# A change to a kernel

A Trainium2 kernel in raw Bass. Each change is traced through the code before it is run; then its result is given, and at the end why.

## The inputs

From the reference program:

~~~python
D_MODEL = 1024
BATCH = 1
SEQ = 512
DEPTH = 4
CHUNK = 64
N_META = 16
N_MIXERS = 3
N_POOL_LAYERS = (DEPTH + 2) // 3
N_DIFF_LAYERS = (DEPTH + 1) // 3
N_CONV_LAYERS = DEPTH // 3
POOL_WINDOWS = (2, 4, 8, 16)
POOL_GROUP = D_MODEL // len(POOL_WINDOWS)
DA_HEADS = 8
DA_HEAD_DIM = D_MODEL // (2 * DA_HEADS)
Q_BLOCK = 128
REL_BUCKETS = 32
REL_MAX_DIST = 128
CONV_WIDTH = 31
FFN_HIDDEN = ((8 * D_MODEL + 3 * 256 - 1) // (3 * 256)) * 256
RMS_EPS = 1e-6
LN_EPS = 1e-5
SUBLN_EPS = 1e-5
kernel_name = 'hybrid_pool_diffattn_conformer_trunk'
_drawn_inputs = setup_inputs
def setup_inputs(seed: int = 0) -> dict:
    key = jax.random.key(seed)
    ks = jax.random.split(key, 32)
    D, F = D_MODEL, FFN_HIDDEN
    return {
        'x': _normal(ks[0], (BATCH, SEQ, D), 1.0),
        'meta_tokens': _normal(ks[1], (N_META, D), 1.0),
        'norm_mix_g': 1.0 + _normal(ks[2], (DEPTH, D), 0.05),
        'norm_ffn_g': 1.0 + _normal(ks[3], (DEPTH, D), 0.05),
        'final_norm_g': 1.0 + _normal(ks[4], (D,), 0.05),
        'rel_bias_table': _normal(ks[5], (REL_BUCKETS, DA_HEADS), 0.5),
        'pool_w': _normal(ks[6], (N_POOL_LAYERS, len(POOL_WINDOWS), POOL_GROUP, POOL_GROUP), POOL_GROUP ** -0.5),
        'pool_b': _normal(ks[7], (N_POOL_LAYERS, D), 0.02),
        'pool_scale': 0.5 + _normal(ks[8], (N_POOL_LAYERS, D), 0.05),
        'attn_w_qkv': _normal(ks[9], (N_DIFF_LAYERS, D, 3 * D), D ** -0.5),
        'attn_w_o': _normal(ks[10], (N_DIFF_LAYERS, D, D), D ** -0.5),
        'attn_lambda_q1': _normal(ks[11], (N_DIFF_LAYERS, DA_HEAD_DIM), 0.1),
        'attn_lambda_k1': _normal(ks[12], (N_DIFF_LAYERS, DA_HEAD_DIM), 0.1),
        'attn_lambda_q2': _normal(ks[13], (N_DIFF_LAYERS, DA_HEAD_DIM), 0.1),
        'attn_lambda_k2': _normal(ks[14], (N_DIFF_LAYERS, DA_HEAD_DIM), 0.1),
        'attn_subln_g': 1.0 + _normal(ks[15], (N_DIFF_LAYERS, 2 * DA_HEAD_DIM), 0.05),
        'conv_w_in': _normal(ks[16], (N_CONV_LAYERS, D, 2 * D), D ** -0.5),
        'conv_b_in': _normal(ks[17], (N_CONV_LAYERS, 2 * D), 0.02),
        'conv_dw_w': _normal(ks[18], (N_CONV_LAYERS, CONV_WIDTH, D), CONV_WIDTH ** -0.5),
        'conv_dw_b': _normal(ks[19], (N_CONV_LAYERS, D), 0.02),
        'conv_ln_g': 1.0 + _normal(ks[20], (N_CONV_LAYERS, D), 0.05),
        'conv_ln_b': _normal(ks[21], (N_CONV_LAYERS, D), 0.02),
        'conv_w_out': _normal(ks[22], (N_CONV_LAYERS, D, D), D ** -0.5),
        'conv_b_out': _normal(ks[23], (N_CONV_LAYERS, D), 0.02),
        'ffn_w_gate': _normal(ks[24], (DEPTH, D, F), D ** -0.5),
        'ffn_w_up': _normal(ks[25], (DEPTH, D, F), D ** -0.5),
        'ffn_w_down': _normal(ks[26], (DEPTH, F, D), F ** -0.5),
    }
def setup_inputs(seed=0):
    import zlib
    import numpy as np
    out = dict(_drawn_inputs(seed))
    spreads = {}
    factors = {'conv_b_in': 6.062, 'conv_dw_b': 3.624, 'conv_ln_b': 6.416, 'conv_b_out': 4.35}
    for name, (base, spread) in spreads.items():
        noise = np.random.default_rng([zlib.crc32(name.encode()), seed]).standard_normal(out[name].shape)
        drawn = base * np.exp(spread * noise) if base else spread * noise
        out[name] = __import__('jax').numpy.asarray(drawn.astype(out[name].dtype))
    for name, factor in factors.items():
        out[name] = (out[name] * factor).astype(out[name].dtype)
    return out
~~~

## The kernel

This version passes the check below. Parts that the changes do not touch are left out, as marked.

~~~python
import math
from contextlib import ExitStack
import numpy as np
import concourse.bass as bass
from concourse import mybir
F32 = mybir.dt.float32
F32R = mybir.dt.float32r
I32 = mybir.dt.int32
ALU = mybir.AluOpType
ACT = mybir.ActivationFunctionType
ds = bass.ds
P = 128
D = 1024
SEQ = 512
META = 16
TOK = META + SEQ
HALF = TOK // 2
NB = D // P
PAIRS = NB // 2
NF = 2816 // P
# ... lines 21 to 30 left out
CUT = 2 * P
# ... lines 32 to 34 left out
TILE_STARTS = (0, P, OVER, OVER + P, TOK - LAST)
# ... lines 36 to 42 left out
QT = SEQ // P
RMS_EPS, LN_EPS, SUBLN_EPS = 1e-6, 1e-5, 1e-5
LAM_INIT = 0.8 - 0.6 * math.exp(-0.3 * 1)
SLOT = 1024
SLOTS = 4
HEAD_F = 4
MID_PARTS = 3
LAST_PAIRS = 3
FFN_PAIRS = 2 * MID_PARTS + LAST_PAIRS
LAST_F = 2 * LAST_PAIRS
PRODUCTS = 7
SUB = SLOT // 2
# ... lines 55 to 60 left out
REL_N = P - REL0
REL_PITCH = 656
BIAS0 = META + 3 * P
# ... lines 64 to 74 stand in the diff
    half, exact = BUCKETS // 2, BUCKETS // 4
    n = abs(rel)
    if n >= exact:
# ... lines 78 to 89 left out
def plan():
    cols, first = [], {}
    def phase(name, sizes):
        first[name] = len(cols)
        cols.extend(sizes)
        assert len(cols) % SLOTS == 0
    for layer in range(4):
        if layer in (0, 3):
            phase(f"pool{layer}", [512] * 4)
        if layer == 1:
            phase("attn", [1024, 1024, 512, 512] * HEADS)
            phase("attn_out", [1024] * NB)
        if layer == 2:
            phase("conv_in", [1024] * (2 * NB))
# ... lines 104 to 110 stand in the diff
class Placer:
    def __init__(self, nc, offset, end):
        self.nc, self.offset, self.end = nc, offset, end
    def __call__(self, name, shape, dt=F32):
        tensor = self.nc.alloc_sbuf_tensor_at(name, shape, dt, offset=self.offset)
        self.offset += -(-4 * int(np.prod(shape[1:])) // 32) * 32
        assert self.offset <= self.end, (name, self.offset - self.end)
        return tensor
class Memory:
    def __init__(self, nc, ctx):
        words = nc.sbuf_bytes_remaining // 4 - 16
        base = -(-nc.sbuf_base // 32) * 32
        end = nc.sbuf_base + 4 * words
# ... lines 124 to 130 stand in the diff
        self.w_hi = new("w_hi", [P, SLOTS, SLOT], F32R)
        self.w_lo = new("w_lo", [P, SLOTS, SLOT], F32R)
        self.ident = new("ident", [P, P])
        self.ones = new("ones", [P, P])
        self.vec = new("vec", [P, NB * ROWS])
        self.rstd = new("rstd", [P, TOK])
        self.sumsq = new("sumsq", [P, TOK])
        self.square = new("square", [P, TOK])
# ... lines 139 to 144 stand in the diff
        self.sub_gain = self.lam_s[:, 5:6]
        self.pool_bs = new("pool_bs", [P, 2, NB])
        keep = new.offset
        new = Placer(nc, keep, end)
        self.z_hi = new("z_hi", [P, TILES, D], F32R)
        z_lo_at = new.offset
# ... lines 151 to 157 left out
        self.vec_rows = new("vec_rows", [ROWS, D])
        self.x_rows = new("x_rows", [P, TILES, D])
        new = Placer(nc, z_lo_at, z_lo_at + 4 * TILES * D)
        self.bands_raw = new("bands_raw", [P, 4, LOW0])
        new = Placer(nc, keep, z_lo_at)
        self.row_squares = new("row_squares", [P, TILES, D])
# ... lines 164 to 170 stand in the diff
        self.silu = new("silu", [P, TOK])
        self.up = new("up", [P, TOK])
        self.hid = new("hid", [P, TOK])
        new = Placer(nc, keep + 4 * 4 * TOK, keep + 4 * 8 * TOK)
        self.x_low = new("x_low", [P, 4 * TOK])
        new = Placer(nc, keep + 4 * 12 * TOK, keep + 4 * 16 * TOK)
        self.x_high = new("x_high", [P, 4 * TOK])
        new = Placer(nc, mix_at, end)
        self.gate4 = new("gate4", [P, 4, HALF])
        self.up4 = new("up4", [P, 4, HALF])
        new = Placer(nc, keep, end)
# ... lines 182 to 214 left out
        new = Placer(nc, keep, end)
# ... lines 216 to 228 left out
        conv_at = new.offset
        self.cv_hi = new("cv_hi", [P, NB * TOK], F32R)
        self.cv_lo = new("cv_lo", [P, NB * TOK], F32R)
# ... lines 232 to 240 stand in the diff
        self.lam_in = sem("lam_in")
        self.table_in = sem("table_in")
        self.rel_once_out = sem("rel_once_out")
# ... lines 244 to 246 left out
        self.out_done = sem("out_done")
# ... lines 248 to 255 left out
        self.hi_ready = sem("hi_ready")
        self.lo_ready = sem("lo_ready")
        self.tile_used = sem("tile_used")
        self.h_ready = sem("h_ready")
# ... lines 260 to 263 left out
        self.rstd_ready = sem("rstd_ready")
# ... lines 265 to 278 left out
        self.tok_ready = sem("tok_ready")
# ... lines 280 to 316 left out
        self.cv_sums = sem("cv_sums")
        self.cv_centred = sem("cv_centred")
        self.cv_scaled = sem("cv_scaled")
# ... lines 320 to 327 stand in the diff
        self.part_read = sem("part_read")
        self.sums_ready = sem("sums_ready")
        self.op_hi = sem("op_hi")
        self.op_lo = sem("op_lo")
        self.products = sem("products")
        self.snaps = sem("snaps")
        self.c22_ready = sem("c22_ready")
        self.c11_ready = sem("c11_ready")
        self.c21_ready = sem("c21_ready")
# ... lines 337 to 339 left out
        self.mixed = sem("mixed")
# ... lines 341 to 364 left out
def trunk(nc, a, out):
    cols, first = plan()
    tiles = len(cols)
    ctx = ExitStack()
    with ctx:
# ... lines 370 to 372 left out
        raw_in = [ctx.enter_context(nc.semaphore(f"raw_in{i}")) for i in range(SLOTS)]
        ps = ctx.enter_context(nc.psum_tensor("ps", [P, 8, 512], F32))
# ... lines 375 to 388 left out
        def raw_of(kind, c0, c1):
            at = 2 * SLOT * (kind == "up")
# ... lines 391 to 400 left out
        def pair_of(layer, q):
            return FFN_PAIRS * layer + q
# ... lines 403 to 408 left out
        def _(sp):
# ... lines 410 to 425 left out
            def load(off, i, per, src, at_col, width):
                slot = off % SLOTS
                sp.dma_start(m.w_raw[:, slot, at_col:at_col + width].rearrange("p (k c) -> p k c", k=src.shape[1]),
                             src).then_inc(raw_in[slot], 16)
# ... lines 430 to 432 left out
            def columns(w, rows0, n_rows, c):
                return w[rows0:rows0 + n_rows, ds(c, P)].rearrange("(k p) c -> p k c", p=P)
# ... lines 435 to 444 left out
            def load_out(name, w, split, per_round):
                t0 = first[name]
                per = per_round * len(split)
                with sp.Fori(0, NB // per_round) as i:
                    for c in range(per):
                        k0, n = sum(split[:c % len(split)]), split[c % len(split)]
# ... lines 451 to 453 left out
            def load_ffn(layer):
                wg, wu, wd = (a[name][layer] for name in ("ffn_w_gate", "ffn_w_up", "ffn_w_down"))
                part0, down0 = first[f"part{layer}"], first[f"down{layer}"]
                def load_product_pair(i, q):
                    f0 = HEAD_F + 2 * q
                    for slot, (w, f) in enumerate(((wg, f0 + 1), (wg, f0), (wu, f0 + 1), (wu, f0))):
                        if q in (0, 2 * MID_PARTS):
                            sp.wait_ge(s.lo_ready, i * 4 + (part0 + 2 * q + slot + 1))
                        else:
                            sp.wait_ge(s.op_lo, i * 12 + 3 * (2 * pair_of(layer, q) - 1 + slot // 2))
                        load(slot, 0, 4, columns(w, 0, D, i * (4 * P) + f * P), 0, SLOT)
                def load_part(i, j):
                    for c in range(4):
                        if j == 0:
                            free(part0 + c, 0, 4)
                        else:
                            sp.wait_ge(s.op_lo, i * 12 + 3 * (2 * pair_of(layer, 2 * j) - 1 + c // 2))
                        rows = wd[0:4 * P, :] if j == 0 else wd[ds(i * (4 * P) + 4 * j * P, 4 * P), :]
                        load(c, 0, 4, rows[:, c * 2 * P:(c + 1) * 2 * P].rearrange("(k p) c -> p k c", p=P), 0, SLOT)
                load_pairs(f"up{layer}", wg, wu, HEAD_F)
                load_part(0, 0)
                with sp.Fori(0, MID_PARTS) as i:
                    load_product_pair(i, 0)
                    load_product_pair(i, 1)
# ... lines 478 to 489 stand in the diff
            with nc.allow_non_contiguous_dma(reason="256 values, once"):
                sp.dma_start(m.table[:, :], a["rel_bias_table"].rearrange("b h -> h b")).then_inc(s.table_in, 16)
# ... lines 492 to 494 left out
            with sp.Fori(0, HEADS) as i:
                for c, (k0, n, c0) in enumerate(((0, 8, 0), (0, 8, D), (0, 4, 2 * D), (4, 4, 2 * D))):
                    free(t0 + c, i, 4)
                    load(t0 + c, i, 4, columns(w, k0 * P, n * P, i * P + c0), 0, n * P)
# ... lines 499 to 501 left out
            load_pairs("conv_in", w[:, 0:D], w[:, D:2 * D], NB)
            load_out("conv_out", a["conv_w_out"][0], (8,), 4)
# ... lines 504 to 516 stand in the diff
            pool.memset(m.tok_x[:, :], 1.0).then_inc(s.tok_cleared, 1)
            pool.memset(m.ident[:, :], 0.0)
            pool.memset(m.ones[:, :], 1.0)
            pool.drain()
            pool.affine_select(out=m.ident[:, :], in_=m.ident[:, :], compare_op=ALU.not_equal, fill=1.0, base=0,
# ... lines 522 to 548 left out
            def sum_squares(r, hn):
                wait(pool, s.token_sums, r)
                wait(pool, s.rstd_sums, spreads(r))
                if r not in SUMS_OF_SQUARES:
                    pool.wait_ge(s.h_ready, NB * hn + 1)
                pool.memset(m.sumsq[:, :], 0.0)
                pool.drain()
                with pool.Fori(0, NB) as d:
                    if r in SUMS_OF_SQUARES:
                        pool.wait_ge(s.square_ready, d + (squares_before(r) + 1))
                        square = blk(m.cv_square if r == R_FFN2 else m.x_square, d)
                    else:
                        pool.wait_ge(s.h_ready, d + (NB * hn + 1))
                        pool.tensor_tensor(m.square[:, :], blk(m.h, d), blk(m.h, d), ALU.mult)
                        pool.drain()
                        square = m.square[:, :]
                    pool.tensor_tensor(m.sumsq[:, :], m.sumsq[:, :], square, ALU.add).then_inc(s.sumsq_ready, 1)
                    pool.drain()
# ... lines 567 to 612 left out
            with pool.Fori(0, NB - 1) as d:
                pool.wait_ge(s.cv_ready, d + 1)
                pool.tensor_tensor(m.cv_sum[:, :], m.cv_sum[:, :], blk(m.cv, d), ALU.add).then_inc(s.cv_summed, 1)
                pool.drain()
            sum_squares(R_FFN2, H_CONV)
            pool.wait_ge(s.bands_out, 16)
            pool.wait_ge(s.tile_used, first["down2"] + 1)
# ... lines 620 to 626 stand in the diff
                for w, xs in ((m.w_hi, (x_hi, x_lo)), (m.w_lo, (x_hi,))):
                    for n, x in enumerate(xs):
                        for hf in range(1 if half == SEQ else 2):
                            mm = pe.matmul(ps[:, bank + hf, 0:half], w[:, slot, col:col + P], x(hf),
                                           start=begin and w is m.w_hi and n == 0, stop=end and w is m.w_lo)
# ... lines 632 to 634 left out
            def sum_tokens(r, starts=(0, 128, 256, 384, TOK - P), bank=7):
                pe.wait_ge(s.sumsq_ready, NB * (pool_sums(r) + 1))
                for n, t in enumerate(starts):
                    if t + P > TOK:
                        pe.matmul(ps[:, bank, n:n + 1], m.sumsq[:, TOK - P:TOK], m.ones[:, 0:1], start=True, stop=True)
                    rows = min(P, TOK - t)
                    mm = pe.matmul(ps[0:rows, bank, n:n + 1], m.sumsq[:, t:t + rows], m.ones[:, 0:1], start=True,
                                   stop=True)
                mm.then_inc(s.token_sums, 1)
            def sum_squares(r, square, between=None):
                nth = SUMS_OF_PAIRS.index(r)
                for j in range(PAIRS):
                    if between and j > 0:
                        between()
                    pe.wait_ge(s.square_pairs, PAIRS * nth + j + 1)
                    for n, t in enumerate((0, 128, 256, 384, TOK - P)):
                        mm = pe.matmul(ps[:, 7, n * PAIRS + j:n * PAIRS + j + 1], blk(square, 2 * j, t, P),
                                       m.ones[:, 0:1], start=True, stop=True)
                mm.then_inc(s.token_sums, 1)
# ... lines 654 to 659 left out
            def pool_layer(name, which, r, yn, hn):
                t0 = first[name]
                def rows_times_weights(i):
                    base = 2 * (i % 4)
                    rows = TILE_ROWS[i]
                    if i == 3 and r not in SUMS_OF_ROWS:
                        pe.wait_ge(s.rstd_ready, r + 1)
                    if i == 4:
                        pe.wait_ge(s.z_ready, TILES * which + 1)
                    for g in range(4):
# ... lines 670 to 673 left out
                        for k in range(2):
                            at = (2 * g + k) * TOK + TILE_STARTS[i]
# ... lines 676 to 694 left out
            def windows(d, which, hn):
# ... lines 696 to 707 left out
                for i, out, c0, c1 in ((1, low, P, CUT), (2, high, 0, WIDE), (3, high, OVER + P - CUT - 1, CUT), (4, high, WIDE - LAST, WIDE)):
                    hi, lo = z_of(i)
                    at = BAND0 + c0 + (CUT if i > 1 else 0) - TILE_STARTS[i]
# ... lines 711 to 828 left out
            def ffn(layer, r, yn, hn, t0=0, half=HALF, pooled=None):
                e0 = HEAD_F * layer + (NB if layer >= 2 else 0)
                hw = min(half, SEQ // 2) if half == SEQ else half
                part0, down0 = first[f"part{layer}"], first[f"down{layer}"]
# ... lines 833 to 835 left out
                def products(i, q, kind):
# ... lines 837 to 840 left out
                    def product(sub, t, bank):
                        for k in range(4):
                            at = sub * SUB + k * P
# ... lines 844 to 869 left out
                def part(i, j):
# ... lines 871 to 878 left out
                    for d in range(4):
                        if d % 2 == 0:
                            pe.wait_ge(s.lo_ready, i * 4 + (t + d // 2 + 1))
                            if j == 0:
                                pe.wait_ge(s.pairs_read, e0 + 3 + d // 2)
                        if j > 0:
                            pe.wait_ge((s.snaps, s.c11_ready, s.c22_ready, s.c21_ready)[d], i * 4 + mats)
                        if d == 0:
                            if j == 0:
                                pe.wait_ge(s.hidden_ready, HEAD_F * layer + 2)
                            else:
                                pe.wait_ge(s.mixed, i * 2 + (pair_of(layer, 2 * j) - 1))
# ... lines 891 to 893 left out
                    else:
                        pe.wait_ge(s.mixed, i * 2 + pair_of(layer, 2 * j))
                    for d in range(4):
                        block_of(d, 2, 4)
                    for d in range(4, NB):
                        if d % 2 == 0:
                            pe.wait_ge(s.lo_ready, i * 4 + (t + d // 2 + 1))
                            pe.wait_ge(s.part_read, i * 4 + (parts0 + 4 * j + d // 2 - 1))
                        block_of(d, 0, 4)
                def down():
                    done = pair_of(layer, FFN_PAIRS)
                    def block_of(d, k0, k1):
                        for k in range(k0, k1):
                            mm = chunk(2 * (d % 4), half, d % SLOTS, k * P, operand(m.hid_hi, k, t0, half),
                                       operand(m.hid_lo, k, t0, half), k == 0, k == LAST_F - 1)
                        if k1 == LAST_F:
                            mm.then_inc(s.tile_used, 1)
                    pe.wait_ge(s.mixed, done - 1)
                    for d in range(2):
                        pe.wait_ge((s.snaps, s.c11_ready)[d], 2 * done)
                        pe.wait_ge(s.lo_ready, down0 + d + 1)
                        block_of(d, 0, LAST_F - 2)
                    pe.wait_ge(s.mixed, done)
                    for d in range(2):
                        block_of(d, LAST_F - 2, LAST_F)
                    pe.wait_ge(s.c21_ready, 2 * done)
                    for d in range(2, NB):
                        pe.wait_ge(s.lo_ready, down0 + d + 1)
# ... lines 922 to 927 stand in the diff
                with pe.Fori(0, MID_PARTS) as i:
                    for q in range(2):
                        products(i, q, "gate")
                        products(i, q, "up")
                    part(i, 1)
# ... lines 933 to 939 stand in the diff
                if k0 == 0:
                    if head and c == 0:
                        pe.wait_ge(s.h_ready, NB * H_FFN0 + 7)
# ... lines 943 to 946 left out
                for k in range(k0, k1):
                    t = tile0 + (c if c < 2 else 2 + k // 4)
                    kk = k if c < 2 else k % 4
                    if kk == 0:
                        pe.wait_ge(s.lo_ready, h * 4 + (t + 1))
# ... lines 952 to 955 left out
                    if kk == (7 if c < 2 else 3):
                        mm.then_inc(s.tile_used, 1)
            def score(h, par, j):
                wait(pe, s.scores_read, h * 5 + j)
                q0 = META + j * P if j < QT else 0
                for part, k0, k1 in score_parts(j):
                    col = part * HALF
# ... lines 963 to 968 left out
            def turn_weights(h, tiles_j):
                for n, j in enumerate(tiles_j):
                    w = (m.weights0, m.weights1)[j % 2]
                    pe.wait_ge(s.weights_ready, h * 5 + (j + 1))
                    for i in range(j + 1):
                        col = (i * len(tiles_j) + n) * P
# ... lines 975 to 977 left out
            def weights_times_v(h):
                parts = [(0, META, m.wtm_hi[:, 0:QT, :].rearrange("p j e -> p (j e)"),
                          m.wtm_lo[:, 0:QT, :].rearrange("p j e -> p (j e)"), 0)]
                for i in range(QT):
                    row, cols_i = (i, slice(i * P, QT * P)) if i < QT - 1 else (1, slice(0, P))
# ... lines 983 to 1153 left out
            sum_squares(R_LN, m.cv_square, lambda: fill(4))
            fill(28)
            spread_rstd(R_LN)
            fill(28)
            conv_out()
# ... lines 1159 to 1175 stand in the diff
                shift = (rounds - 1) * (n_groups // rounds) * per_group if last else 0
                base = t0 + 2 + g * per_group
                return [(base + c, cols[base + c + shift] if base + c + shift < tiles else 0)
# ... lines 1179 to 1181 left out
        def _(act):
            def split_hi(t, i, per, n):
                if n == 0:
                    return
                slot = t % SLOTS
                act.wait_ge(raw_in[slot], (i * (per // SLOTS) + (t // SLOTS + 1 + pairs_done(first, t))) * 16)
                if t >= SLOTS:
                    act.wait_ge(s.tile_used, i * per + (t - SLOTS + 1))
                act.activation(m.w_hi[:, slot, 0:n], m.w_raw[:, slot, 0:n], ACT.Copy).then_inc(s.hi_ready, 1)
            def y_hi(d, hn, yn, row, t0, n):
                act.wait_ge(s.h_ready, d + (NB * hn + 1))
                act.activation(blk(m.y_hi, d, t0, n), blk(m.h, d, t0, n), ACT.Copy, scale=vec_col(row, d))\
                   .then_inc(s.y_hi_ready, 1)
            def squares(ready, ready0, src, square):
                for d in range(NB):
                    act.wait_ge(ready, ready0 + d + 1)
                    act.activation(blk(square, d), blk(src, d), ACT.Square).then_inc(s.square_ready, 1)
# ... lines 1199 to 1253 left out
            def ffn(layer, hn, yn, row, t0=0, n=TOK):
                f0, hw = HEAD_F * layer, n // 2
                part0, down0 = first[f"part{layer}"], first[f"down{layer}"]
# ... lines 1257 to 1291 left out
                def tile_hi(i, j, c):
                    act.wait_ge(raw_in[c], i * 48 + (part0 // 4 + j + 1 + pair_of(layer, 2 * j)) * 16)
                    act.wait_ge(s.products, i * 28 + (14 * pair_of(layer, 2 * j) - 7))
                    act.activation(m.w_hi[:, c, :], m.w_raw[:, c, :], ACT.Copy).then_inc(s.hi_ready, 1)
                def unit(i, q, kind, begin, between, second, third):
                    begin()
                    act.wait_ge(s.products, i * 28 + (PRODUCTS * matrix_of(layer, q, kind) + 1))
                    bank, dst = (0, m.sumsq[:, 0:hw]) if kind == "gate" else (1, m.sumsq[:, HALF:HALF + hw])
                    act.activation(dst, ps[:, bank, 0:hw], ACT.Copy).then_inc(s.snaps, 1)
# ... lines 1301 to 1303 left out
                def silu_gate(i, q):
                    act.wait_ge(s.c21_ready, i * 4 + (2 * pair_of(layer, q) + 1))
                    act.activation(m.gate4[:, :, 0:hw], m.gate4[:, :, 0:hw], ACT.Silu).then_inc(s.silu_parts, 1)
                def mixed_hi(i, q, b):
                    act.wait_ge(s.hid_mixed, i * 2 + (pair_of(layer, q) + 1))
                    act.activation(hid_pair(m.hid_hi, b, t0, hw), four(m.up4, hw), ACT.Copy).then_inc(s.mixed_hi, 1)
                def nothing():
                    pass
                def product_pair(i, q, b, begin, second, third):
                    unit(i, q, "gate", lambda: operands_hi(i, q, "up", 1),
                         lambda: mixed_hi(i, q - 1, b - 2) if b else None,
                         lambda: operands_hi(i, q, "up", 2), lambda: operands_hi(i, q, "up", 3))
                    unit(i, q, "up", begin, lambda: silu_gate(i, q), second, third)
# ... lines 1317 to 1330 left out
                with act.Fori(0, MID_PARTS) as i:
                    product_pair(i, 0, 0, *next_gate(i, 1))
                    product_pair(i, 1, 2, lambda: [tile_hi(i, 1, c) for c in (0, 1)],
                                 lambda: tile_hi(i, 1, 2), lambda: tile_hi(i, 1, 3))
                    part(i, 1)
                for n_pair in range(LAST_PAIRS - 1):
                    q = 2 * MID_PARTS + n_pair
                    product_pair(0, q, 2 * n_pair, *next_gate(0, q + 1))
# ... lines 1339 to 1347 stand in the diff
                rows = P if j < QT else META
                keys = META + (j + 1) * P if j < QT else META
# ... lines 1350 to 1365 left out
            def copy_rows(h):
# ... lines 1367 to 1370 left out
                act.activation(m.o_raw[:, 0:META], ps[:, 5, 0:META], ACT.Copy).then_inc(s.o_copied, 1)
                act.wait_ge(s.o_copied, h + 1)
                act.activation(m.o_sq[:, :], m.o_raw[:, :], ACT.Square).then_inc(s.o_squares, 1)
            def o_hi(h):
                act.wait_ge(s.o_normed, h + 1)
                act.activation(blk(m.o_hi, h), m.o_raw[:, :], ACT.Copy).then_inc(s.o_hi_ready, 1)
# ... lines 1377 to 1422 left out
            for i, n in enumerate(TILE_ROWS):
                act.wait_ge(x_in[i], 32 if i == 0 else 16)
                e = act.activation(m.row_squares[0:n, i, :], m.x_rows[0:n, i, :], ACT.Square,
                                   accum_out=m.tok_x[0:n, i:i + 1])
# ... lines 1427 to 1446 left out
            def conv_gate(c):
# ... lines 1448 to 1450 left out
                for tap in range(TENSOR_TAPS):
                    for dst, w in ((m.tap_hi, m.vec_hi), (m.tap_lo, m.vec_lo)):
                        e = act.activation(dst[:, par, tap, :], m.ident[:, :], ACT.Copy,
                                           scale=w[:, ds(c * ROWS + (ROW_DW + tap), 1)].bitcast(F32))
# ... lines 1455 to 1459 left out
                act.activation(m.u_hi[:, par, :], m.cv_u[:, :], ACT.Copy).then_inc(s.u_hi_ready, 1)
            conv_parity = [0]
            act.wait_ge(s.tile_used, first["conv_in"])
            act.activation(m.vec_hi[:, :], m.vec[:, :], ACT.Copy).then_inc(s.vec_hi_ready, 1)
# ... lines 1464 to 1468 left out
            for c in range(NB):
# ... lines 1470 to 1473 left out
                act.activation(blk(m.cv_hi, c), blk(m.cv, c), ACT.Copy).then_inc(s.cv_hi_ready, 1)
            def conv_out(d):
                y_hi(d, H_CONV, Y_FFN2, ROW_FFN + 2, 0, TOK)
                act.activation(blk(m.cv_square, d), blk(m.h, d), ACT.Square).then_inc(s.square_ready, 1)
            rounds("conv_out", NB, 1, 2, conv_out, True, 2)
# ... lines 1479 to 1484 stand in the diff
                if n == 0:
                    return
                slot = t % SLOTS
                dve.wait_ge(s.hi_ready, i * per + (t + 1))
                dve.tensor_tensor(m.w_lo[:, slot, 0:n], m.w_raw[:, slot, 0:n],
                                  m.w_hi[:, slot, 0:n].bitcast(F32), ALU.subtract).then_inc(s.lo_ready, 1)
            def y_lo(d, yn, row, t0, n):
# ... lines 1492 to 1495 left out
            def rsqrt(x, r, n):
                t = m.tok_t[:, 0:n]
                dve.drain()
                dve.tensor_scalar(m.tok_i[:, 0:n], x.bitcast(I32), 1, None, ALU.logical_shift_right)
                dve.drain()
                dve.tensor_scalar(r.bitcast(I32), m.tok_i[:, 0:n], -1, RSQRT_SEED, ALU.mult, ALU.add)
                for _ in range(3):
                    dve.drain()
                    dve.scalar_tensor_tensor(out=t, in0=r, scalar=-0.5, in1=r, op0=ALU.mult, op1=ALU.mult)
                    dve.drain()
                    dve.tensor_tensor(t, t, x, ALU.mult)
                    dve.drain()
                    dve.scalar_tensor_tensor(out=r, in0=t, scalar=1.5, in1=r, op0=ALU.add, op1=ALU.mult)
                dve.drain()
            def add_squares(r, j, square):
                dve.wait_ge(s.square_ready, squares_before(r) + 2 * j + 2)
                a, b = blk(square, 2 * j), blk(square, 2 * j + 1)
                dve.tensor_tensor(a, a, b, ALU.add).then_inc(s.square_pairs, 1)
            def rstd_of(r, eps, n=5, spread=True):
                dve.wait_ge(s.token_sums, r + 1)
                sums = m.tok_x[:, 0:n] if r in SUMS_OF_ROWS else ps[:, 7, 0:n]
                if r in SUMS_OF_PAIRS:
                    sums = m.tok_x[:, 0:n]
                    dve.tensor_reduce(out=sums, in_=ps[:, 7, 0:n * PAIRS].rearrange("p (n j) -> p n j", j=PAIRS),
                                      axis=mybir.AxisListType.X, op=ALU.add)
                    dve.drain()
                e = dve.tensor_scalar(m.tok_x[:, 0:n], sums, 1.0 / D, eps, ALU.mult, ALU.add)
                if not spread:
                    e.then_inc(s.rstd_ready, 1)
                rsqrt(m.tok_x[:, 0:n], m.tok_r[:, 0:n], n)
                if not spread:
                    dve.engine_nop().then_inc(s.tok_ready, 1)
                    return
                for i in range(QT):
                    dve.tensor_scalar(m.square[:, i * P:(i + 1) * P], m.ident[:, :], m.tok_r[:, i:i + 1], None,
                                      ALU.mult)
                dve.tensor_scalar(m.square[:, QT * P:TOK], m.ident[:, P - META:P], m.tok_r[:, QT:QT + 1], None,
                                  ALU.mult).then_inc(s.diag_ready, 1)
                dve.wait_ge(s.rstd_sums, spreads(r) + 1)
                dve.tensor_copy(halves(m.rstd[:, :]), banks(6, HALF)).then_inc(s.rstd_ready, 1)
                dve.drain()
# ... lines 1537 to 1601 left out
            def out_rounds(name, per_group, n_rounds, half, t0, bank_bias, yn, row, sets=(0, 4), early=0):
                def add(d):
# ... lines 1604 to 1619 left out
            def ffn(layer, r, yn, row, t0=0, half=HALF):
# ... lines 1621 to 1623 left out
                part0, down0 = first[f"part{layer}"], first[f"down{layer}"]
# ... lines 1625 to 1631 left out
                def factor_lo(nth, first_t, n_t, src):
                    dve.wait_ge(s.t_hi_ready, 4 * layer + nth)
                    at = (slice(None), slice(first_t, first_t + n_t) if n_t > 1 else first_t, slice(None), slice(0, hw))
# ... lines 1635 to 1671 left out
                def operands_lo(i, q, kind, step):
# ... lines 1673 to 1675 left out
                    at = slice(sub * SUB, (sub + c1 - c0) * SUB)
# ... lines 1677 to 1691 left out
                def add_c11(i, q, kind):
                    dst, at = (m.gate4, 0) if kind == "gate" else (m.up4, HALF)
# ... lines 1694 to 1721 left out
                def product_pair(i, q, b, begin, second, third):
                    if b:
                        mix(i, q - 1)
                    prepare(i, q, "up")
                    add_c11(i, q, "gate")
                    if b:
                        mixed_lo(i, q - 1, b - 2)
                    operands_lo(i, q, "up", 2)
                    add_c22(i, q, "gate")
                    operands_lo(i, q, "up", 3)
                    add_c21(i, q, "gate")
                    begin()
                    add_c11(i, q, "up")
                    second()
                    add_c22(i, q, "up")
                    third()
# ... lines 1738 to 1740 left out
                def tile_lo(i, j, c):
                    dve.wait_ge(s.hi_ready, i * 4 + (part0 + 4 * j + c + 1))
                    dve.tensor_tensor(m.w_lo[:, c, :], m.w_raw[:, c, :], m.w_hi[:, c, :].bitcast(F32), ALU.subtract)\
                       .then_inc(s.lo_ready, 1)
                def add_part(i, j, c):
                    dve.wait_ge(s.tile_used, i * 4 + (part0 + 4 * j + c + 1))
# ... lines 1747 to 1752 left out
                    dve.tensor_tensor(hd, src, hd, ALU.add).then_inc(s.part_read, 1)
# ... lines 1754 to 1767 left out
                def nothing():
# ... lines 1769 to 1774 left out
                with dve.Fori(0, MID_PARTS) as i:
                    product_pair(i, 0, 0, *next_gate(i, 1))
                    product_pair(i, 1, 2, lambda: [tile_lo(i, 1, c) for c in (0, 1)],
                                 lambda: tile_lo(i, 1, 2), lambda: tile_lo(i, 1, 3))
                    part(i, 1)
                for n_pair in range(LAST_PAIRS - 1):
# ... lines 1781 to 1789 stand in the diff
                keys = META + (j + 1) * P if j < QT else META
                col = BIAS0 - META - j * P if j < QT else BIAS0
                dve.drain()
# ... lines 1793 to 1796 left out
                for part, k0, k1 in score_parts(j):
                    top = (m.row_max, m.row_max1)[part]
                    for c in range(2):
                        bank = (4, proj_banks(par, 1))[part] + c
# ... lines 1801 to 1808 left out
            def combine(h, j):
# ... lines 1810 to 1818 left out
                dve.scalar_tensor_tensor(out=w[0:rows, 0:keys], in0=m.scores[0:rows, 1, 0:keys],
                                         scalar=m.row_ratio[0:rows, 0:1], in1=m.scores[0:rows, 0, 0:keys],
                                         op0=ALU.mult, op1=ALU.add).then_inc(s.weights_ready, 1)
# ... lines 1822 to 1825 left out
            def weights_lo(h, what, j0, j1):
# ... lines 1827 to 1829 left out
                at = (slice(None), slice(0, keys), slice(j0 * P, (j1 + 1) * P))
# ... lines 1831 to 1926 left out
            for i, n in enumerate(TILE_ROWS):
                dve.wait_ge(s.rows_turned, i + 1)
                seen = CUT - OVER if i == 2 else 0
                at = TILE_STARTS[i] + seen
# ... lines 1931 to 1968 left out
            def conv_block(c):
# ... lines 1970 to 1983 left out
                for n, tap in enumerate(range(TENSOR_TAPS, TAPS)):
# ... lines 1985 to 1994 left out
                    if n == 3:
                        dve.wait_ge(s.u_hi_ready, c + 1)
                        dve.tensor_tensor(m.u_lo[:, par, :], m.cv_u[:, :], m.u_hi[:, par, :].bitcast(F32),
                                          ALU.subtract).then_inc(s.u_lo_ready, 1)
# ... lines 1999 to 2029 left out
                cv_lo(c)
            out_rounds("conv_out", 1, 2, HALF, 0, ROW_CONV_OUT, Y_FFN2, ROW_FFN + 2, (0, 2, 4, 6), 2)
# ... lines 2032 to 2045 stand in the diff
    ffn_w_gate ffn_w_up ffn_w_down""".split()
def kernel(**inputs):
    import concourse.bacc as bacc
# ... lines 2049 to 2058 left out
~~~

## The check

Each version is built for the chip and then run in the instruction-level simulator with its race detector on. The run must end, and the outputs must be finite and agree with the reference within bounds. A version can fail by a data race, a semaphore race, a deadlock, NaN or inf, wrong values, a read of memory that it has not written, or a refusal by the build. The simulator fills memory that was never written with NaN and refuses most reads of bytes that still belong to an earlier tile.

## Change 1, to the kernel above

~~~diff
--- before.py
+++ after.py
@@ -64,11 +64,11 @@
 (ROW_MIX, ROW_FFN, ROW_POOL_B, ROW_POOL_S, ROW_CONV_IN, ROW_DW, ROW_DWB, ROW_LNG, ROW_LNB,
  ROW_CONV_OUT, ROW_SUBLN) = 0, 4, 8, 10, 12, 14, 45, 46, 47, 48, 49
 ROWS = 50
-(R_POOL0, R_FFN0, R_ATTN, R_FFN1, R_CONV, R_LN, R_FFN2, R_POOL3, R_FFN3, R_FINAL) = range(10)
+(R_POOL0, R_FFN0, R_ATTN, R_FFN1, R_CONV, R_LN, R_FFN2, R_POOL3, R_FFN3) = range(9)
 SUMS_OF_ROWS = (R_POOL0,)
 SUMS_OF_PAIRS = (R_LN,)
 SUMS_OF_SQUARES = (R_FFN0, R_FFN2, R_FFN3)
-(H_IN, H_POOL0, H_FFN0, H_ATTN, H_FFN1, H_CONV, H_FFN2, H_POOL3, H_FFN3) = range(9)
+(H_IN, H_POOL0, H_FFN0, H_ATTN, H_FFN1, H_CONV, H_FFN2, H_POOL3) = range(8)
 (Y_POOL0, Y_FFN0, Y_ATTN, Y_FFN1, Y_CONV, Y_FFN2, Y_POOL3, Y_FFN3) = range(8)
 SPREADS = (R_FFN0, R_ATTN, R_FFN1, R_CONV, R_LN, R_FFN2, R_FFN3)
 def t5_bucket(rel):
@@ -104,7 +104,10 @@
             phase("conv_out", [1024] * NB)
         phase(f"up{layer}", [1024] * (2 * HEAD_F))
         phase(f"part{layer}", [1024] * (4 * (1 + MID_PARTS)))
-        phase(f"down{layer}", [LAST_F * P] * NB)
+        if layer < 3:
+            phase(f"down{layer}", [LAST_F * P] * NB)
+    first["down3"] = len(cols)
+    cols.extend([SLOT] * LAST_F)
     return cols, first
 def pairs_done(first, t):
     return FFN_PAIRS * sum(t >= first[f"down{layer}"] for layer in range(4))
@@ -124,7 +127,6 @@
         ctx.enter_context(nc.sbuf_tensor("arena", [P, words], F32))
         new = Placer(nc, base, end)
         self.h = new("h", [P, NB * TOK])
-        y_at = new.offset
         self.y_hi = new("y_hi", [P, NB * TOK], F32R)
         self.y_lo = new("y_lo", [P, NB * TOK], F32R)
         self.w_raw = new("w_raw", [P, SLOTS, SLOT])
@@ -139,6 +141,7 @@
         self.tok_x = new("tok_x", [P, 8])
         self.tok_r = new("tok_r", [P, 8])
         self.tok_t = new("tok_t", [P, 8])
+        self.row_parts = new("row_parts", [P, 2 * QT])
         self.tok_i = new("tok_i", [P, 8], I32)
         self.lam_s = new("lam_s", [P, 8])
         self.neg_lam = self.lam_s[:, 4:5]
@@ -164,7 +167,9 @@
         new = Placer(nc, keep, end)
         self.hid_hi = new("hid_hi", [P, NB * TOK], F32R)
         self.hid_lo = new("hid_lo", [P, NB * TOK], F32R)
+        t_at = new.offset
         self.t_hi = new("t_hi", [P, PRODUCTS, 4, HALF], F32R)
+        t_lo_at = new.offset
         self.t_lo = new("t_lo", [P, PRODUCTS, 4, HALF], F32R)
         mix_at = new.offset
         self.gate = new("gate", [P, TOK])
@@ -232,9 +237,10 @@
         new = Placer(nc, conv_at, new.offset)
         self.tap_hi = new("tap_hi", [P, 2, TENSOR_TAPS, P], F32R)
         self.tap_lo = new("tap_lo", [P, 2, TENSOR_TAPS, P], F32R)
-        new = Placer(nc, y_at, end)
+        new = Placer(nc, t_at, t_lo_at)
         self.out_rows = new("out_rows", [P, QT, D])
         self.gain_rows = new("gain_rows", [P, D])
+        self.out_squares = new("out_squares", [P, D])
 class Semaphores:
     def __init__(self, sem):
         self.vec_in = sem("vec_in")
@@ -320,8 +326,11 @@
         self.cv_silu_ready = sem("cv_silu_ready")
         self.cv_hi_ready = sem("cv_hi_ready")
         self.cv_lo_ready = sem("cv_lo_ready")
-        self.out_turned = sem("out_turned")
-        self.out_ready = sem("out_ready")
+        self.rows_done = sem("rows_done")
+        self.row_summed = sem("row_summed")
+        self.first_gained = sem("first_gained")
+        self.first_ready = sem("first_ready")
+        self.second_ready = sem("second_ready")
         self.x_made = sem("x_made")
         self.t_hi_ready = sem("t_hi_ready")
         self.t_ready = sem("t_ready")
@@ -478,12 +487,16 @@
                     load_part(i, 1)
                 for q in range(2 * MID_PARTS, FFN_PAIRS):
                     load_product_pair(0, q)
-                for d in range(NB):
+                for d in range(NB if layer < 3 else LAST_F):
                     if d < 4:
                         sp.wait_ge(s.op_lo, 3 * (2 * pair_of(layer, FFN_PAIRS) - 1 + d // 2))
                     else:
                         free(down0 + d, 0, 4)
-                    load(d, 0, 4, columns(wd, (NF - LAST_F) * P, LAST_F * P, d * P), 0, LAST_F * P)
+                    if layer < 3:
+                        load(d, 0, 4, columns(wd, (NF - LAST_F) * P, LAST_F * P, d * P), 0, LAST_F * P)
+                    else:
+                        row = (NF - LAST_F + d) * P
+                        load(d, 0, 4, wd[row:row + P, :].rearrange("(o p) c -> p o c", o=1), 0, SLOT)
             load_pool("pool0", 0)
             for n, name in enumerate(("attn_lambda_q1", "attn_lambda_k1", "attn_lambda_q2", "attn_lambda_k2")):
                 sp.dma_start(m.lam_rows[:, n, :], a[name].to_broadcast([P, HEAD_DIM])).then_inc(s.lam_in, 16)
@@ -504,13 +517,14 @@
             load_ffn(2)
             load_pool("pool3", 1)
             load_ffn(3)
-            sp.wait_ge(s.tile_used, tiles)
+            sp.wait_ge(s.products, 2 * PRODUCTS * pair_of(3, FFN_PAIRS))
             sp.dma_start(m.gain_rows[:, :], a["final_norm_g"].rearrange("(o n) -> o n", o=1).to_broadcast([P, D]))\
                 .then_inc(s.gain_in, 16)
             for i in range(QT):
-                sp.wait_ge(s.out_ready, i + 1)
-                sp.dma_start(out[0, i * P:(i + 1) * P, :], m.out_rows[:, i, :]).then_inc(s.out_done, 16)
-            sp.wait_ge(s.out_done, 16 * QT)
+                for ready, c in ((s.first_ready, 0), (s.second_ready, SEQ)):
+                    sp.wait_ge(ready, i + 1)
+                    sp.dma_start(out[0, i * P:(i + 1) * P, c:c + SEQ], m.out_rows[:, i, c:c + SEQ]).then_inc(s.out_done, 16)
+            sp.wait_ge(s.out_done, 16 * 2 * QT)
         @block.gpsimd
         def _(pool):
             pool.memset(m.vec_rows[:, :], 0.0).then_inc(s.vec_zeroed, 1)
@@ -620,7 +634,6 @@
             pool.dma_start(m.bands[:, :, :], bands_dram).then_inc(s.bands_in, 16)
             sum_squares(R_POOL3, H_FFN2)
             sum_squares(R_FFN3, H_POOL3)
-            sum_squares(R_FINAL, H_FFN3)
         @block.tensor
         def _(pe):
             def chunk(bank, half, slot, col, x_hi, x_lo, begin, end):
@@ -922,6 +935,40 @@
                         if d >= 4:
                             pe.wait_ge(s.h_ready, NB * (hn + 1) + d - 3)
                         block_of(d, 0, LAST_F)
+                def down_rows():
+                    done = pair_of(layer, FFN_PAIRS)
+                    def weights(t, more, k, c):
+                        return t[:, k, c:c + SEQ] if k < SLOTS else more[:, (k - SLOTS) * SLOT + c:(k - SLOTS) * SLOT + c + SEQ]
+                    def rows_of(i, b, k0, k1):
+                        at, c = META + i * P, b * SEQ
+                        bank = ps[:, 2 * i + b, :]
+                        if k0 == 0:
+                            for d in range(4):
+                                col = (4 * b + d) * TOK + at
+                                pe.matmul(bank[:, d * P:(d + 1) * P], m.h[:, col:col + P], m.ident[:, :], start=d == 0,
+                                          stop=False, is_transpose=True)
+                        for k in range(k0, k1):
+                            pe.wait_ge(s.lo_ready, down0 + k + 1)
+                            x_hi, x_lo = (t[:, k * TOK + at:k * TOK + at + P] for t in (m.hid_hi, m.hid_lo))
+                            w_hi, w_lo = weights(m.w_hi, m.y_hi, k, c), weights(m.w_lo, m.y_lo, k, c)
+                            for n, (x, w) in enumerate(((x_hi, w_hi), (x_lo, w_hi), (x_hi, w_lo))):
+                                mm = pe.matmul(bank, x, w, start=False, stop=k == LAST_F - 1 and n == 2)
+                        if k1 == LAST_F:
+                            mm.then_inc(s.rows_done, 1)
+                    pe.wait_ge(s.part_read, 4 * (1 + MID_PARTS) * (layer + 1))
+                    pe.wait_ge(s.mixed, done - 1)
+                    for i in range(2):
+                        pe.wait_ge((s.snaps, s.c11_ready)[i], 2 * done)
+                        for b in range(2):
+                            rows_of(i, b, 0, LAST_F - 2)
+                    pe.wait_ge(s.mixed, done)
+                    for i in range(2):
+                        for b in range(2):
+                            rows_of(i, b, LAST_F - 2, LAST_F)
+                    for i in range(2, QT):
+                        pe.wait_ge((s.c22_ready, s.c21_ready)[i - 2], 2 * done)
+                        for b in range(2):
+                            rows_of(i, b, 0, LAST_F)
                 pair_layer(f"up{layer}", HEAD_F, e0, r, yn, hn, t0, half, pooled=pooled)
                 part(0, 0)
                 pe.wait_ge(s.t_ready, 4 * (layer + 1))
@@ -933,7 +980,10 @@
                 for q in range(2 * MID_PARTS, FFN_PAIRS):
                     products(0, q, "gate")
                     products(0, q, "up")
-                down()
+                if layer < 3:
+                    down()
+                else:
+                    down_rows()
             def project(h, par, c, k0, k1):
                 head = isinstance(h, int) and h == 0
                 tile0 = first["attn"]
@@ -1159,17 +1209,6 @@
             ffn(2, R_FFN2, Y_FFN2, H_CONV)
             pool_layer("pool3", 1, R_POOL3, Y_POOL3, H_POOL3)
             ffn(3, R_FFN3, Y_FFN3, H_POOL3, META, SEQ, pooled=1)
-            pe.wait_ge(s.h_ready, NB * (H_FFN3 + 1))
-            for i in range(QT):
-                if i == 3:
-                    pe.wait_ge(s.rstd_ready, R_FINAL + 1)
-                for d in range(NB):
-                    col = d * TOK + META + i * P
-                    mm = pe.transpose(ps[:, 2 * i + d // 4, (d % 4) * P:(d % 4 + 1) * P], m.h[:, col:col + P],
-                                      m.ident[:, :])
-                mm.then_inc(s.out_turned, 1)
-                if i == 2:
-                    sum_tokens(R_FINAL, [META + j * P for j in range(QT)])
         def ahead(name, n_groups, per_group, rounds):
             t0 = first[name]
             def tiles_of(last, g):
@@ -1339,9 +1378,20 @@
                 def down_tiles():
                     act.wait_ge(s.products, PRODUCTS * (2 * pair_of(layer, FFN_PAIRS) - 1))
                     for c in range(2):
-                        split_hi(down0 + c, 0, 0, LAST_F * P)
-                product_pair(0, FFN_PAIRS - 1, 2 * LAST_PAIRS - 2, down_tiles, nothing, nothing)
+                        split_hi(down0 + c, 0, 0, cols[down0 + c])
+                def more_tiles():
+                    for c in (2, 3):
+                        split_hi(down0 + c, 0, 0, SLOT)
+                product_pair(0, FFN_PAIRS - 1, 2 * LAST_PAIRS - 2, down_tiles, nothing, nothing if layer < 3 else more_tiles)
                 mixed_hi(0, FFN_PAIRS - 1, 2 * LAST_PAIRS - 2)
+                if layer == 3:
+                    act.wait_ge(s.products, 2 * PRODUCTS * pair_of(layer, FFN_PAIRS))
+                    for c in range(SLOTS, LAST_F):
+                        t = down0 + c
+                        act.wait_ge(raw_in[t % SLOTS], (t // SLOTS + 1 + pairs_done(first, t)) * 16)
+                        act.activation(m.y_hi[:, (c - SLOTS) * SLOT:(c - SLOTS + 1) * SLOT], m.w_raw[:, t % SLOTS, :], ACT.Copy)\
+                            .then_inc(s.hi_ready, 1)
+                    return
                 rounds(f"down{layer}", NB, 1, 2,
                        lambda d: None if row is None else y_hi(d, hn, yn, row, 0, TOK))
             def exponentials(h, j):
@@ -1479,6 +1529,15 @@
             ffn(2, H_FFN2, Y_POOL3, ROW_MIX + 3)
             pool_layer("pool3", 1, R_POOL3, Y_POOL3, H_POOL3, Y_FFN3, ROW_FFN + 3)
             ffn(3, None, None, None, META, SEQ)
+            for i in range(QT):
+                for b in range(2):
+                    act.wait_ge(s.rows_done, 2 * i + b + 1)
+                    act.activation(m.out_squares[:, b * SEQ:(b + 1) * SEQ], ps[:, 2 * i + b, :], ACT.Square,
+                                   accum_out=m.row_parts[:, 2 * i + b:2 * i + b + 1]).then_inc(s.row_summed, 1)
+                act.wait_ge(s.first_gained, i + 1)
+                act.wait_ge(s.tok_ready, 2 + i + 1)
+                act.activation(m.out_rows[:, i, 0:SEQ], m.out_rows[:, i, 0:SEQ], ACT.Copy, scale=m.tok_r[:, i:i + 1])\
+                    .then_inc(s.first_ready, 1)
         @block.vector
         def _(dve):
             def split_lo(t, i, per, n):
@@ -1781,9 +1840,17 @@
                     q = 2 * MID_PARTS + n_pair
                     product_pair(0, q, 2 * n_pair, *next_gate(0, q + 1))
                 product_pair(0, FFN_PAIRS - 1, 2 * LAST_PAIRS - 2,
-                             lambda: [split_lo(down0 + c, 0, 0, LAST_F * P) for c in range(2)], nothing, nothing)
+                             lambda: [split_lo(down0 + c, 0, 0, cols[down0 + c]) for c in range(2)], nothing,
+                             nothing if layer < 3 else lambda: [split_lo(down0 + c, 0, 0, SLOT) for c in (2, 3)])
                 mix(0, FFN_PAIRS - 1)
                 mixed_lo(0, FFN_PAIRS - 1, 2 * LAST_PAIRS - 2)
+                if layer == 3:
+                    for c in range(SLOTS, LAST_F):
+                        at = slice((c - SLOTS) * SLOT, (c - SLOTS + 1) * SLOT)
+                        dve.wait_ge(s.hi_ready, down0 + c + 1)
+                        dve.tensor_tensor(m.y_lo[:, at], m.w_raw[:, (down0 + c) % SLOTS, :], m.y_hi[:, at].bitcast(F32),
+                                          ALU.subtract).then_inc(s.lo_ready, 1)
+                    return
                 out_rounds(f"down{layer}", 1, 2, half, t0, None, yn, row, (0, 2, 4, 6))
             def row_maxima(h, par, j):
                 rows = P if j < QT else META
@@ -2032,14 +2099,22 @@
             ffn(2, R_FFN2, Y_POOL3, ROW_MIX + 3)
             pool_layer("pool3", 1, R_POOL3, Y_FFN3, H_POOL3, ROW_FFN + 3)
             ffn(3, R_FFN3, None, None, META, SEQ)
-            rstd_of(R_FINAL, RMS_EPS, QT, False)
             dve.wait_ge(s.gain_in, 16)
             for i in range(QT):
-                dve.wait_ge(s.out_turned, i + 1)
-                dve.scalar_tensor_tensor(out=m.out_rows[:, i, :].rearrange("p (b n) -> p b n", b=2),
-                                         in0=ps[:, 2 * i:2 * i + 2, :], scalar=m.tok_r[:, i:i + 1],
-                                         in1=m.gain_rows[:, :].rearrange("p (b n) -> p b n", b=2),
-                                         op0=ALU.mult, op1=ALU.mult).then_inc(s.out_ready, 1)
+                x, r = m.tok_x[:, i:i + 1], m.tok_r[:, i:i + 1]
+                dve.wait_ge(s.rows_done, 2 * i + 1)
+                dve.tensor_tensor(m.out_rows[:, i, 0:SEQ], ps[:, 2 * i, :], m.gain_rows[:, 0:SEQ], ALU.mult)\
+                   .then_inc(s.first_gained, 1)
+                dve.wait_ge(s.row_summed, 2 * i + 1)
+                dve.tensor_scalar(x, m.row_parts[:, 2 * i:2 * i + 1], 1.0 / D, RMS_EPS, ALU.mult, ALU.add)
+                dve.drain()
+                dve.wait_ge(s.row_summed, 2 * i + 2)
+                dve.scalar_tensor_tensor(out=x, in0=m.row_parts[:, 2 * i + 1:2 * i + 2], scalar=1.0 / D, in1=x,
+                                         op0=ALU.mult, op1=ALU.add)
+                rsqrt(x, r, 1)
+                dve.engine_nop().then_inc(s.tok_ready, 1)
+                dve.scalar_tensor_tensor(out=m.out_rows[:, i, SEQ:], in0=ps[:, 2 * i + 1, :], scalar=r,
+                                         in1=m.gain_rows[:, SEQ:], op0=ALU.mult, op1=ALU.mult).then_inc(s.second_ready, 1)
 INPUTS = """x meta_tokens norm_mix_g norm_ffn_g final_norm_g rel_bias_table pool_w pool_b pool_scale
     attn_w_qkv attn_w_o attn_lambda_q1 attn_lambda_k1 attn_lambda_q2 attn_lambda_k2 attn_subln_g
     conv_w_in conv_b_in conv_dw_w conv_dw_b conv_ln_g conv_ln_b conv_w_out conv_b_out
~~~

### Trace

1. The hunks, in order.
- Constants: `R_FINAL` and `H_FFN3` are removed.
- `plan`: `down3` becomes `LAST_F` = 6 tiles of `SLOT` = 1024 columns, outside `phase`.
- `y_at` is removed; `row_parts` [P, 8] is added; `t_at` and `t_lo_at` are recorded.
- `out_rows`, `gain_rows` and the new `out_squares` move into the bytes of `t_hi`.
- Semaphores: `rows_done`, `row_summed`, `first_gained`, `first_ready`, `second_ready` replace `out_turned`, `out_ready`.
- SP: layer 3 loads six row tiles of `wd`; the gain load waits on `products`; the output leaves in 8 DMAs.
- Pool: `sum_squares(R_FINAL, H_FFN3)` is removed.
- PE: `down_rows` writes banks 0 to 7; the final transposes go.
- ACT and DVE: tiles 2 and 3 are split earlier; tiles 4 and 5 go to `y_hi`, `y_lo`.
- ACT tail: `Square` from `ps[:, 2*i+b, :]`, then a scaled copy of `out_rows`.
- DVE tail: reads banks 2i and 2i+1, `row_parts`, `tok_x`, `tok_r`.

2. Space. `t_hi` holds 7 × 4 × 264 = 7392 words, 29568 bytes. The three tensors take 4096 + 1024 + 1024 = 6144 words, 24576 bytes, which leaves 4992 bytes, so the `Placer` assert holds. `row_parts` adds 32 bytes.

3. Does the gain load overwrite live `t_hi`? `FFN_PAIRS` = 9 and `pair_of(3, 9)` = 36, so SP waits for `products` ≥ 2 × 7 × 36 = 504. That is the count after the last product of the last matrix. The reads of `t_hi` inside `product` are left out. `out_rows` and `out_squares` are first written after `rows_done`, which PE raises later still.

4. Weight loads. `NF - LAST_F` = 16, so d = 0..5 loads rows 2048 to 2815, slots 0, 1, 2, 3, 0, 1. For d = 4, `free(down0 + 4, 0, 4)` is called; its body is left out. ACT waits `raw_in[t % 4]` ≥ (t // 4 + 1 + 36) × 16, the formula of `split_hi`; `first["down3"]` is set, so `pairs_done` still gives 36. Only the count after `down0` changes, 6 for 8. DVE waits `hi_ready` ≥ `down0 + c + 1` and PE waits `lo_ready` ≥ `down0 + k + 1` for k up to 5; six increments of each exist.

5. `more_tiles` calls `split_hi` for tiles `down0 + 2` and `down0 + 3`. Its wait `tile_used` ≥ t − 3 asks at most `down0`, which the last `part` has reached. Is `w_hi` slot 2 or 3 still read by the last "up" products? Where `unit` calls `third` is left out, as is the slot that `product` reads. The two tiles written to `y_hi` come after `products` ≥ 504, and `y_lo` is written after `hi_ready`, so they follow all products.

6. `rows_of`, i = 0, b = 0: `at` = 16, `col` = d × 528 + 16, bank 0. For i = 3, b = 1, d = 3: `col` = 7 × 528 + 400 = 4096, ending at 4224 = `NB * TOK`, in bounds, bank 7. Only d = 0 has `start=True`. The Trainium skill, PSUM — Partial Sum Buffer, states that a first matmul clears the bits of the whole bank, that a later one overwrites where a bit is clear, and that an fp32 transpose did set its bits. So the four transposes overwrite 128 columns each, and the 18 matmuls add on top. The output is 512 fp32 columns, one bank. Banks 0 to 3 stay open across `pe.wait_ge(s.mixed, done)`, each with its own group. `h` is read after `part_read` ≥ 4 × 4 × 4 = 64, the total of `add_part` over four layers. Banks 0 to 3 are entered after `snaps` or `c11_ready` ≥ 72; ACT raises `snaps` on its copy of bank 0 or 1, and which product banks `c11_ready` frees is in lines left out.

7. Order of `rows_done`. In the second loop it rises for (0,0), (0,1), (1,0), (1,1): values 1 to 4; then (2,0) to (3,1): values 5 to 8. Value 2i + b + 1 means bank 2i + b is complete, since the increment sits on the last matmul and matmuls complete in program order.

8. The readers of bank 2i. ACT: `act.wait_ge(s.rows_done, 2 * i + b + 1)`, then `Square` of `ps[:, 2 * i + b, :]`. DVE: `dve.wait_ge(s.rows_done, 2 * i + 1)`, then `tensor_tensor` with `ps[:, 2 * i, :]`. Does anything order the two reads?
- i = 0, b = 0: both wait for `rows_done` ≥ 1 and both read bank 0, partitions 0 to 127, all 512 columns.
- DVE waits `row_summed` ≥ 1 only after its read. ACT waits `first_gained` ≥ 1 only after both squares.
- i = 1: ACT reaches bank 2 after `tok_ready` ≥ 3 and its copy; DVE reaches bank 2 after its own `scalar_tensor_tensor`. ACT has seen DVE only up to `engine_nop` of trip 0; DVE has seen `row_summed` ≥ 2, which is bank 1. Neither read of bank 2 precedes the other.
- i = 3: bank 6, `rows_done` ≥ 7, the same pattern.

The Trainium skill, PSUM — Partial Sum Buffer, states that two engines on one bank and quadrant at once raise a collision error, a ScalarE read against a VectorE read included. No semaphore edge joins these two reads on any even bank, so this is an unguarded bank conflict.

9. Odd banks. DVE reads `ps[:, 2 * i + 1, :]` after `dve.wait_ge(s.row_summed, 2 * i + 2)`, raised by ACT's square of that bank. This pair is ordered, which the even banks are not.

10. Small operands. `row_parts` column 2i + b is written by `accum_out` and read after `row_summed`; the builder's handling of an uncleared accumulator target is not printed. `x` is written, drained, updated, and `rsqrt` opens and ends with `dve.drain()`. ACT waits `tok_ready` ≥ 2 + i + 1; the only earlier printed increments are in `rstd_of` with `spread` false, whose two pool-layer calls are left out. `tok_r` columns differ per trip. `out_rows[:, i, 0:SEQ]` passes DVE → ACT by `first_gained` and ACT → SP by `first_ready`; the upper half goes by `second_ready`. Each DVE instruction takes one PSUM tensor input. `out_done` reaches 8 × 16 = 128, as awaited.

11. Removed blocks. The waits on `h_ready` for `H_FFN3`, `rstd_ready`, `out_turned`, `token_sums` and `out_ready` go with their producers. No printed line still names `R_FINAL` or `H_FFN3`, and SP no longer waits `tile_used` ≥ `tiles`, which `down_rows` would never raise.

12. Weighing. Space, indices, accumulation and semaphore counts close on the printed lines. The slots in step 5 and the bank entries in step 6 rest on lines left out. The pair in step 8 lacks an ordering edge on every schedule, first on bank 0 when `rows_done` reaches 1. The forecast is a PSUM bank conflict between ACT's `Square` and DVE's `tensor_tensor`, reported as a data race.

Verdict before the run: it fails with a data race (chance of passing: 25 in 100).

### Result

The version failed with a data race.

~~~text
PsumBankConflict: PSUM bank conflict (core 0): Activation READ(ps) and the earlier DVE READ(ps) both use PSUM bank 0, partitions 0-31, and nothing orders them: the earlier instruction is DVE instruction #2268 and engine Activation is only synchronized with DVE instructions through #2267.
Prior Instruction I-18945 : DVE TensorTensor wait:S[rows_done]>=1 out=[dt.float32@out_rows_137_set:[[4096, 128], [1, 512]]] in=[dt.float32@ps_set:[[4096, 128], [1, 512]], dt.float32@gain_rows_138_set:[[1024, 128], [1, 512]]] op=AluOpType.mult  update:S[first_gained]++1
Current Instruction I-14985 : ACT Activation wait:S[rows_done]>=1 out=[dt.float32@out_squares_139_set:[[1024, 128], [1, 512]], dt.float32@row_parts_64_set:[[8, 128], [1, 1]]] in=[dt.float32@ps_set:[[4096, 128], [1, 512]], 0, 1, 0] func=ActivationFunctionType.Square  update:S[row_summed]++1
~~~

## Trying a fix

Step 8 found this fault: in the message, ACT's `Square` and DVE's `tensor_tensor`, instruction #2268, both wait only for `rows_done` ≥ 1 and read bank 0. Moving DVE's existing `row_summed` wait above its read orders every even bank, as step 9's odd banks already are.

~~~diff
--- before.py
+++ after.py
@@ -2104,7 +2104,7 @@
                 x, r = m.tok_x[:, i:i + 1], m.tok_r[:, i:i + 1]
                 dve.wait_ge(s.rows_done, 2 * i + 1)
+                dve.wait_ge(s.row_summed, 2 * i + 1)
                 dve.tensor_tensor(m.out_rows[:, i, 0:SEQ], ps[:, 2 * i, :], m.gain_rows[:, 0:SEQ], ALU.mult)\
                    .then_inc(s.first_gained, 1)
-                dve.wait_ge(s.row_summed, 2 * i + 1)
                 dve.tensor_scalar(x, m.row_parts[:, 2 * i:2 * i + 1], 1.0 / D, RMS_EPS, ALU.mult, ALU.add)
                 dve.drain()
~~~

DVE reads bank 2i only after ACT's square of it has completed. ACT raises `row_summed` twice per trip before it waits for `first_gained`, so the moved wait closes no cycle, and no count or space total changes. The remaining risk is a fault that the conflict hid: banks 4 to 7 entered on waits whose readers are left out, the total of `tok_ready`, or the values. A pass is likely. Chance of passing: 86 in 100.

The patched version passed the check.

The pass confirms that with this wait in place the simulator finds no fault in the whole run; the patched version was not run on a chip. The patch cures the fault and keeps the change. It gives up the overlap of the two reads of each even bank, while DVE may still read bank 2i beside ACT's square of bank 2i + 1. The `rows_done` wait that it keeps is now implied by `row_summed`.

## Why change 1 failed

The deciding rule comes from the Trainium skill, PSUM — Partial Sum Buffer: two engines may not use one bank and quadrant at once, two readers included. A wait on PE's `rows_done` orders each reader after the matmuls only. A chip is harmed too when the reads overlap: that page reports error status 1004 and mostly wrong read data. Before the change, the printed tail read each finished bank from DVE alone.

The trace in hindsight. The forecast of the trace was right, and step 8 decided it. Steps 3, 4, 5, 6 and 10 rested in part on what is not printed: the `t_hi` reads in `product`, the body of `free`, the slots at `third`, the banks freed by `c11_ready`, the two earlier `tok_ready` increments and the handling of `accum_out`. The patched version leaves all of these unchanged and passed, so they are closed for the simulator's check; on a chip they were not run. The trace named no second fault, and the run of the patched version showed none.

To carry over. When a change lets two different engines among TensorE, ScalarE and VectorE access the same PSUM bank and quadrant, two reads included, check that semaphore waits, direct or through another engine, order one access after the completion of the other. Two readers that both wait only on the matmul's semaphore are ordered after the write but not against each other.
